# A change to a kernel

A Trainium2 kernel in Tile. Each change is traced through the code before it is run; then its result is given, and at the end why.

## The inputs

From the reference program:

~~~python
D_MODEL = 1024
BATCH = 1
SEQ = 1024
DEPTH = 1
CHUNK = 64
WIDTH_A = D_MODEL // 2
HEAD_DIM_A = 128
N_HEADS_A = WIDTH_A // HEAD_DIM_A
CONV_K = 4
WIDTH_B = D_MODEL - WIDTH_A
HEAD_DIM_B = 64
N_HEADS_B = WIDTH_B // HEAD_DIM_B
IDX_HEADS = 8
IDX_DIM = 64
TOPK_KEYS_MAX = 256
Q_BLOCK = 128
REL_BUCKETS = 32
REL_MAX_DIST = 1024
N_EXPERTS = 32
TOP_K = 4
D_FF_EXPERT = 1024
SWIGLU_ALPHA = 1.702
SWIGLU_LIMIT = 7.0
MOE_BLOCK = 128
EPS = 1e-6
IN_SPLITS = (3 * WIDTH_A, WIDTH_A, N_HEADS_A, N_HEADS_A, 3 * WIDTH_B, IDX_HEADS * IDX_DIM, IDX_DIM, IDX_HEADS)
D_IN = 3 * WIDTH_A + WIDTH_A + 2 * N_HEADS_A + 3 * WIDTH_B + IDX_HEADS * IDX_DIM + IDX_DIM + IDX_HEADS
kernel_name = "hybrid_gdn_dsa_moe_block"
_drawn_inputs = setup_inputs
def setup_inputs(seed: int = 0) -> dict:
    key = jax.random.key(seed)
    ks = jax.random.split(key, 24)
    f32 = jnp.float32
    nrm = lambda k, shape, s: jax.random.normal(k, shape, f32) * s
    D = D_MODEL
    return {
        'x': nrm(ks[0], (BATCH, SEQ, D), 1.0),
        'c': nrm(ks[1], (BATCH, D), 1.0),
        'rel_bias': nrm(ks[2], (REL_BUCKETS, N_HEADS_B), 0.5),
        'mod_w': nrm(ks[3], (DEPTH, D, 6 * D), 0.5 * D ** -0.5),
        'mod_b': nrm(ks[4], (DEPTH, 6 * D), 0.02),
        'norm_mix_w': 1.0 + nrm(ks[5], (DEPTH, D), 0.02),
        'norm_ffn_w': 1.0 + nrm(ks[6], (DEPTH, D), 0.02),
        'w_in': nrm(ks[7], (DEPTH, D, D_IN), D ** -0.5),
        'conv_w': nrm(ks[8], (DEPTH, CONV_K, 3 * WIDTH_A), 0.5),
        'a_log': jnp.log(jax.random.uniform(ks[9], (DEPTH, N_HEADS_A), f32, 1.0, 16.0)),
        'dt_bias': nrm(ks[10], (DEPTH, N_HEADS_A), 0.1),
        'gdn_norm_w': 1.0 + nrm(ks[11], (DEPTH, HEAD_DIM_A), 0.02),
        'q_norm_w': 1.0 + nrm(ks[12], (DEPTH, HEAD_DIM_B), 0.02),
        'k_norm_w': 1.0 + nrm(ks[13], (DEPTH, HEAD_DIM_B), 0.02),
        'w_out': nrm(ks[14], (DEPTH, D, D), D ** -0.5),
        'router_w': nrm(ks[15], (DEPTH, D, N_EXPERTS), D ** -0.5),
        'router_b': nrm(ks[16], (DEPTH, N_EXPERTS), 0.01),
        'w1': nrm(ks[17], (DEPTH, N_EXPERTS, D, 2 * D_FF_EXPERT), D ** -0.5),
        'b1': nrm(ks[18], (DEPTH, N_EXPERTS, 2 * D_FF_EXPERT), 0.02),
        'w2': nrm(ks[19], (DEPTH, N_EXPERTS, D_FF_EXPERT, D), D_FF_EXPERT ** -0.5),
        'b2': nrm(ks[20], (DEPTH, N_EXPERTS, D), 0.02),
    }
def setup_inputs(seed=0):
    import zlib
    import numpy as np
    out = dict(_drawn_inputs(seed))
    spreads = {}
    factors = {'rel_bias': 3.423,
     'norm_mix_w': 5.654,
     'norm_ffn_w': 12.367,
     'a_log': 3.345,
     'dt_bias': 8.0,
     'gdn_norm_w': 8.0,
     'q_norm_w': 8.0,
     'k_norm_w': 8.0,
     'router_b': 27.218,
     'b1': 27.709,
     'b2': 64.0}
    for name, (base, spread) in spreads.items():
        noise = np.random.default_rng([zlib.crc32(name.encode()), seed]).standard_normal(out[name].shape)
        drawn = base * np.exp(spread * noise) if base else spread * noise
        out[name] = __import__('jax').numpy.asarray(drawn.astype(out[name].dtype))
    for name, factor in factors.items():
        out[name] = (out[name] * factor).astype(out[name].dtype)
    return out
~~~

## The kernel

This version passes the check below. Parts that the changes do not touch are left out, as marked.

~~~python
import math
from contextlib import ExitStack
import ml_dtypes
import numpy as np
import concourse.bass as bass
import concourse.tile as tile
from concourse import mybir
from concourse.masks import make_identity
F32 = mybir.dt.float32
F32R = mybir.dt.float32r
BF = mybir.dt.bfloat16
I32 = mybir.dt.int32
AF = mybir.ActivationFunctionType
ALU = mybir.AluOpType
AX = mybir.AxisListType
PSUM = bass.MemoryType.PSUM
DRAM = bass.MemoryType.DRAM
P = 128
T = 1024
D = 1024
NT = T // P
KD = D // P
NH_A = 4
NH_B = 8
NE = 32
# ... lines 26 to 29 left out
ALPHA = 1.702
ITER = 12
STOP = None
LAG2 = 2
# ... lines 34 to 43 stand in the diff
def prepare(x, c, rel_bias, mod_w, mod_b, norm_mix_w, norm_ffn_w, w_in, conv_w, a_log, dt_bias,
            gdn_norm_w, q_norm_w, k_norm_w, w_out, router_w, router_b, w1, b1, w2, b2):
    f = lambda t: np.ascontiguousarray(np.asarray(t))
    A = {}
    A['x'] = f(x).reshape(T, D)
# ... lines 49 to 93 left out
        same = (r >> (k + 1)) == (c >> (k + 1))
# ... lines 95 to 97 left out
def bcast_rows(ap, n, off=0, parts=P):
    return bass.AP(tensor=ap.tensor, offset=ap.offset + off, ap=[[0, parts], [1, n]])
def mix(*streams):
    st = [[iter(g), n, 0] for g, n in streams]
# ... lines 102 to 111 left out
    for _ in stream:
        pass
class K:
    def __init__(self, nc, tc, A, out, dbg):
        self.nc, self.tc, self.A, self.out, self.dbg = nc, tc, A, out, dbg
        self.es = ExitStack()
# ... lines 118 to 120 left out
    def build(self):
        nc, tc, A = self.nc, self.tc, self.A
        with ExitStack() as es:
            self.cp = cp = es.enter_context(tc.tile_pool(name="const", bufs=1))
            self.dr = es.enter_context(tc.tile_pool(name="dram", bufs=1, space=DRAM))
            self.ident = cp.tile([P, P], F32, name="ident")
# ... lines 127 to 134 left out
            self.dQK = dt("dQK", [8, P, T])
            self.dV = dt("dV", [T, 512])
            self.dM = dt("dM", [4, D])
# ... lines 138 to 144 stand in the diff
                    self.lin = self.mp.tile([P, NT, 32], F32, name="lin")
                    self.masks = [self.mp.tile([P, P * (i + 1)], BF, name=f"mask{i}") for i in range(NT)]
                    em.enter_context(self.phase1())
                    yp = es.enter_context(self.pool("yT"))
# ... lines 149 to 156 left out
    def pool(self, name, bufs=1, **kw):
        return self.tc.tile_pool(name=name, bufs=bufs, reuse_waits="tile", **kw)
    def split(self, raw, hi, lo):
        nc = self.nc
        nc.scalar.copy(hi, raw)
        nc.vector.tensor_tensor(lo, raw, hi, op=ALU.subtract)
    def mm3(self, ps, xh, xl, yh, yl, n=KD):
# ... lines 164 to 168 left out
    def phase1(self):
        nc, tc, A = self.nc, self.tc, self.A
        with ExitStack() as es:
# ... lines 172 to 200 left out
                ps = pmm.tile([P, 512], F32, name="mm")
# ... lines 202 to 223 left out
                r = raw.tile([P, KD, 256], F32, name="raw")
                nc.sync.dma_start(r[:, :, :n], src)
                wh = wp.tile([P, KD, 256], F32R, name="wh")
                wl = wp.tile([P, KD, 256], F32R, name="wl")
# ... lines 228 to 251 left out
                ps = pmm.tile([P, 512], F32, name="mm")
# ... lines 253 to 258 left out
                ps = pmm.tile([P, 512], F32, name="mm")
# ... lines 260 to 265 left out
            sm = kp.tile([P, T], F32, name="narrow")
# ... lines 267 to 269 left out
                    ps = pmm.tile([P, 512], F32, name="mm")
# ... lines 271 to 287 left out
            pl = pmm.tile([P, 512], F32, name="mm")
# ... lines 289 to 345 left out
                    ps = pmm.tile([P, 512], F32, name="mm")
# ... lines 347 to 350 left out
            def square(sq, u, *rest):
# ... lines 352 to 357 left out
                waiting.append((sh, sl) + rest)
# ... lines 359 to 479 left out
        nc.vector.tensor_scalar(v, ss, scale, EPS, op0=ALU.mult, op1=ALU.add)
        nc.vector.tensor_scalar(y, v.bitcast(I32), 1, None, op0=ALU.logical_shift_right)
# ... lines 482 to 500 left out
    def topk(self, sc, st):
        nc, tc = self.nc, self.tc
        NB = 6
        lo, mx, dl, mid, cnt, half, ex, up, need = (st.tile([P, NB], F32, name=n, bufs=1) for n in
                                                    ("lo", "mx", "dl", "mid", "cnt", "half", "ex", "up", "need"))
# ... lines 506 to 515 left out
        def count(b, at):
            nc.vector.tensor_scalar(one()[:, :P * (b + 1)], sc[b], at[:, b - 2:b - 1], 0.0, op0=ALU.is_ge, op1=ALU.add,
                                    accum_out=cnt[:, b - 2:b - 1])
# ... lines 519 to 584 left out
        nc.vector.tensor_reduce(exm, self.ex, axis=AX.X, op=ALU.max)
# ... lines 586 to 599 left out
        nc, tc, A = self.nc, self.tc, self.A
# ... lines 601 to 607 left out
                bank = lambda: self.pg.tile([P, 512], F32, name="mm")
# ... lines 609 to 624 left out
        nc, A = self.nc, self.A
# ... lines 626 to 646 left out
        nc.scalar.activation(e, t, AF.Exp, scale=-1.0)
# ... lines 648 to 650 left out
        same = gp.tile([P, NT, NH_A], I32, name="gsame")
        nc.vector.tensor_scalar(same, u, 0.0, None, op0=ALU.is_equal)
# ... lines 653 to 665 left out
        blk = gp.tile([P, P], F32, name="gblk")
# ... lines 667 to 671 left out
        self.blk = blk
        nc.gpsimd.affine_select(cum, blk, pattern=[[1, P]], compare_op=ALU.is_ge, fill=0.0, base=0, channel_multiplier=-1)
        nc.gpsimd.affine_select(one, blk, pattern=[[-1, P]], compare_op=ALU.is_gt, fill=0.0, base=0, channel_multiplier=1)
# ... lines 675 to 679 left out
        ps = psum.tile([P, 512], F32, name="mm")
# ... lines 681 to 688 left out
        pr = psum.tile([P, 512], F32, name="mm")
# ... lines 690 to 700 left out
        ps = psum.tile([P, 512], F32, name="mm")
# ... lines 702 to 722 left out
        nc.gpsimd.affine_select(self.id16, self.id16, pattern=[[1, 16], [-1, 16]], compare_op=ALU.not_equal, fill=1.0, base=0,
                                channel_multiplier=0)
    def turns(self, gp, name, shape, n, bufs):
        return (gp if n % bufs else self.ep).tile(shape, F32, name=f"{name}{n % bufs}", bufs=1)
    def gdn_pre(self, gp, n, d, bank):
        nc, ep = self.nc, self.ep
        h, half = divmod(n, 2)
# ... lines 730 to 732 left out
        if True:
# ... lines 734 to 789 left out
            WQ = self.turns(gp, "WQ", [P, 4, 2, P], n, 3)
# ... lines 791 to 794 left out
    def gdn_solve(self, gp, n, q):
        nc, A, pg = self.nc, self.A, self.pg
        (h, half), rr = divmod(n, 2), n % 2
        flat = lambda t: t.rearrange("p a b -> p (a b)")
        bank = lambda: pg.tile([P, 512], F32, name="mm")
# ... lines 800 to 807 left out
        src = self.dA[h, half]
# ... lines 809 to 823 left out
        if True:
# ... lines 825 to 845 left out
            U = big("U", 2)
# ... lines 847 to 860 left out
        h, half = divmod(n, 2)
        bank = lambda: pg.tile([P, 512], F32, name="mm")
# ... lines 863 to 898 left out
        h, half = divmod(n, 2)
# ... lines 900 to 912 left out
            ps = pg.tile([P, 512], F32, name="mm")
# ... lines 914 to 919 left out
        nc, A = self.nc, self.A
# ... lines 921 to 925 left out
        pair = self.pairs[j]
# ... lines 927 to 948 left out
        src = self.dT[2 * j + e]
        nc.sync.dma_start(Tb, bass.AP(tensor=src.tensor, offset=src.offset + 127, ap=[[TLEN - 1, P], [1, T]]))
        pair[e] = Sq, K2, Tb
        yield
    def dsa_values(self, dp, j):
        pair = self.pairs[j]
# ... lines 955 to 958 left out
    def dsa(self, dp):
# ... lines 960 to 962 left out
        behind = []
        turned = []
        blocks = [(h, b) for h in range(NH_B) for b in range(NT)]
# ... lines 966 to 968 left out
            L = dp.tile([P, T], F32, name="L", bufs=LAG + 2)
# ... lines 970 to 973 left out
        for at, (h, b) in enumerate(blocks + [(None, None)] * (LAG + LAG2)):
# ... lines 975 to 1000 left out
            if len(behind) == LAG or behind and h is None:
                pL = behind[0].pop("L")
                PT = []
                pb = behind[0]["b"]
                for j0 in range(0, pb + 1, 4):
                    nj = min(4, pb + 1 - j0)
                    ps = self.pt.tile([P, 512], F32, name="tr")
                    for t in range(nj):
                        nc.tensor.transpose(ps[:, t * P:(t + 1) * P], pL[:, (j0 + t) * P:(j0 + t + 1) * P], self.ident)
                    PT.append(dp.tile([P, 4, P], F32, name="PT", bufs=PTB))
# ... lines 1011 to 1013 left out
            if len(turned) > LAG2 or turned and h is None:
                PT, q = turned.pop(0)
                pj, pe, pb, pv, pyo, pr = (q[n] for n in ("j", "e", "b", "v", "yo", "r"))
                po = self.pt.tile([P, 512], F32, name="tr")
# ... lines 1018 to 1020 left out
                if pe == 1 and pb % 4 == 3:
                    ps = self.pt.tile([P, 512], F32, name="tr")
                    for t in range(4):
                        nc.tensor.transpose(ps[:, t * P:(t + 1) * P], pyo[:, pb - 3 + t].rearrange("p e d -> p (e d)"), self.ident)
                    nc.scalar.copy(self.yT[:, 4 + pj, P * (pb - 3):P * (pb + 1)], ps)
            if h is not None:
                behind.append(dict(j=j, e=e, b=b, v=v, yo=yo, L=L, r=mx[:, 4:5]))
# ... lines 1028 to 1047 stand in the diff
            pmm = es.enter_context(self.pool("p3mm", 2, space=PSUM))
            pbig = es.enter_context(self.pool("p3big", 2, space=PSUM))
            self.rings()
            wo = list(zip(self.hi, self.lo))
            wo += [tuple(hp.tile([P, 2, 512], F32R, name=f"{n}{i}") for n in ("wohi", "wolo")) for i in range(NW, 8)]
# ... lines 1053 to 1058 left out
            it32 = hp.tile([P, NE], F32, name="it32")
            nc.gpsimd.iota(it32, pattern=[[1, NE]], base=0, channel_multiplier=0, allow_small_or_imprecise_dtypes=True)
            before = hp.tile([P, P], BF, name="before")
            onesb = hp.tile([P, P], BF, name="onesb")
# ... lines 1063 to 1068 stand in the diff
                c = slice(i * P, (i + 1) * P)
                yh = st.tile([P, KD, P], F32R, name="yh")
                yl = st.tile([P, KD, P], F32R, name="yl")
                self.split(self.yT[:, :, c], yh, yl)
# ... lines 1073 to 1084 left out
            nf = st.tile([P, D], F32, name="x2", bufs=3)
# ... lines 1086 to 1088 left out
            self.g2b = g2b = self.wp.tile([P, D], F32, name="g2b")
# ... lines 1090 to 1092 left out
            c0 = hp.tile([P, NE], F32, name="c0")
# ... lines 1094 to 1099 left out
                pg = pmm.tile([P, 512], F32, name="x2T")
# ... lines 1101 to 1106 left out
                    pb = pmm.tile([P, 512], F32, name="x2T")
# ... lines 1108 to 1111 left out
            for i in range(NT):
# ... lines 1113 to 1120 left out
                if i == 0:
                    nc.scalar.dma_start(g2b, bcast_rows(self.dM, D, 3 * D))
                    b2f = st.tile([P, D], F32, name="x2", bufs=3)[:96]
# ... lines 1124 to 1128 left out
                    pc = pmm.tile([P, 512], F32, name="mm")
                    for k in range(KD):
                        nc.tensor.matmul(pc[:, :NE], cT[:, 0, k:k + 1].to_broadcast([P, P]), rw[:, k], start=(k == 0), stop=(k == KD - 1))
                    nc.vector.tensor_tensor(c0, c0, pc[:, :NE], op=ALU.add)
                    rws = hp.tile([P, KD, NE], F32, name="rws")
                    nc.gpsimd.tensor_tensor(rws, rw, cT[:, 1, :, None].to_broadcast([P, KD, NE]), op=ALU.mult)
# ... lines 1135 to 1141 stand in the diff
                top = ExitStack()
                if i == NT - 1:
                    top.enter_context(tc.high_priority(200))
                x2 = st.tile([P, D], F32, name="x2", bufs=3)
                hT = st.tile([P, KD, P], F32, name="hT2", bufs=1)
                for q in range(2):
# ... lines 1148 to 1150 left out
                    pt = pmm.tile([P, 512], F32, name="x2T")
# ... lines 1152 to 1168 left out
                pl = pmm.tile([P, 512], F32, name="mm")
# ... lines 1170 to 1175 left out
                i8 = st.tile([P, 8], mybir.dt.uint32, name="ri8")
                nc.vector.max(m8, lg)
# ... lines 1178 to 1184 stand in the diff
                nc.vector.tensor_reduce(M, E4.rearrange("p k n -> p n k"), axis=AX.X, op=ALU.add)
                Mb = st.tile([P, NE], BF, name="rMb")
                nc.vector.tensor_copy(Mb, M)
                pp_ = pmm.tile([P, 512], F32, name="mm")
                nc.tensor.matmul(pp_[:, :NE], before, Mb, start=True, stop=False)
                nc.tensor.matmul(pp_[:, :NE], onesb, mtot, start=False, stop=True)
                mt = st.tile([P, NE], BF, name="mtot2")
                nc.vector.tensor_tensor(mt, mtot, Mb, op=ALU.add)
                mtot = mt
# ... lines 1194 to 1223 stand in the diff
    def rings(self):
        wp = self.wp
        self.lo = [wp.tile([P, 2, 512], F32R, name=f"lo{i}") for i in range(2)]
        self.raw = [wp.tile([P, 4, 512], F32, name=f"raw{i}") for i in range(4)]
        self.hi = [wp.tile([P, 2, 512], F32R, name=f"hi{i}") for i in range(NW)]
        self.lo += [wp.tile([P, 2, 512], F32R, name=f"lo{i}") for i in range(2, NW)]
# ... lines 1230 to 1233 left out
    def moe_consts(self, st):
        nc, A, wp = self.nc, self.A, self.wp
        nc.gpsimd.tensor_scalar(self.g2b, self.g2b, 1.0 / ALPHA, None, op0=ALU.mult)
        self.bias = wp.tile([P, 1024], F32R, name="bias")
        self.sel = wp.tile([P, 2, NE], F32R, name="sel")
        for c in range(4):
            b = st.tile([P, 256], F32, name="braw", bufs=1)
            s = slice(256 * c, 256 * c + 256)
            for r in range(4):
                c0 = 1024 * (r // 2) + 256 * c
# ... lines 1244 to 1248 left out
        sel = st.tile([P, 2, NE], F32, name="selr", bufs=1)
# ... lines 1250 to 1253 left out
        self.c7 = wp.tile([P, 2], F32, name="c7")
        nc.gpsimd.memset(self.c7[:, 0:1], 7.0)
        nc.gpsimd.memset(self.c7[:, 1:2], 7.0 * ALPHA)
    def split_ring(self, g):
# ... lines 1258 to 1403 stand in the diff
            pt = self.ptr.tile([P, 512], F32, name="tr")
            for k in range(4):
                nc.tensor.transpose(pt[:, k * P:(k + 1) * P], xg[:, (4 * q + k) * P:(4 * q + k + 1) * P], self.ident)
            p4 = pt.rearrange("p (a b) -> p a b", a=4)
            nc.scalar.copy(xT[:, 0, 4 * q:4 * q + 4], p4)
            nc.vector.tensor_tensor(xT[:, 1, 4 * q:4 * q + 4], p4, xT[:, 0, 4 * q:4 * q + 4], op=ALU.subtract)
    def transpose_half(self, xg, xT):
        nc = self.nc
        pt = self.ptr.tile([P, 512], F32, name="tr")
        for k in range(KD):
            nc.tensor.transpose(pt[:, k * 64:(k + 1) * 64], xg[0:64, k * P:(k + 1) * P], self.ident[0:64, 0:64])
# ... lines 1415 to 1508 stand in the diff
    import concourse.tile as _tile
    from concourse import mybir as _mybir
# ... lines 1511 to 1521 left out
~~~

## The check

Each version is built for the chip and then run in the instruction-level simulator with its race detector on. The run must end, and the outputs must be finite and agree with the reference within bounds. A version can fail by a data race, a semaphore race, a deadlock, NaN or inf, wrong values, a read of memory that it has not written, or a refusal by the build. The simulator fills memory that was never written with NaN and refuses most reads of bytes that still belong to an earlier tile. Tile gives a tile its slot at its first write; tiles of one tag take their slots in the order in which the code first writes them, while other ready work may be reordered; a deadlock over slots is found when the kernel is built. The race detector takes semaphore waits and drains, with what follows from them, as order. Queue order serves between TensorE's matmuls and transposes, except in the row-tile case below; on another engine it does not order a compute instruction's write after an earlier compute instruction's read, whatever the distance. It also counts as data races, when nothing orders them, two engines on one PSUM bank and 32-partition quadrant, reads included; two matmuls from different row tiles of one tiling mode into one bank and quadrant; and two Pool instructions in which different Q7 cores both read or both write the same 16 partitions, the cores being counted from each operand's start partition. A wait on an engine's compute instruction covers its earlier compute instructions. Most reads of SBUF or PSUM bytes last written under another tensor's name are refused, padding included.

## Change 1, to the kernel above

~~~diff
--- before.py
+++ after.py
@@ -34,10 +34,9 @@
 PTB = 5
 LAG = 1
 ROWS = T + P
-NI = 4
 NS = 12
 KEEP = 1
-NR, NW, LOOK = 10, 5, 4
+NR, NW, LOOK = 10, 7, 5
 def col_order():
     qkv_a, z, b, a, qkv_b, qi, ki, wi = np.split(np.arange(4176), np.cumsum([1536, 512, 4, 4, 1536, 512, 64]))
     return qkv_a, z, b, a, qkv_b, qi, ki, wi
@@ -138,7 +137,8 @@
             self.dS = dt("dS", [24, T])
             self.dRQ = dt("dRQ", [24, T])
             self.dGC = dt("dGC", [NH_A, T])
-            self.dH = dt("dH", [ROWS, D])
+            self.dH = dt("dH", [T, D])
+            self.dL = dt("dL", [P * NE * 8, 2], I32)
             if True:
                 with ExitStack() as em:
                     self.mp = em.enter_context(self.pool("mixc", side="right"))
@@ -1028,20 +1028,9 @@
             yield
     def phase3(self):
         nc, tc, A, pp = self.nc, self.tc, self.A, self.pp
-        self.posm = pp.tile([P, NT, NE], F32, name="posm")
-        self.R = R = pp.tile([P, NT, NE, 6], BF, name="R")
-        self.slot = pp.tile([P, 256], BF, name="slot")
-        self.pidx = pp.tile([P, 2], F32, name="pidx")
         self.cnt = pp.tile([P, NE], I32, name="cnt")
-        self.ga = [[pp.tile([P, 1], F32, name=f"ga{b}{i}") for i in range(NI)] for b in range(2)]
-        self.ix = [[pp.tile([P, 1], I32, name=f"ix{b}{i}") for i in range(NI)] for b in range(2)]
-        nc.gpsimd.iota(self.slot, pattern=[[1, 256]], base=0, channel_multiplier=0, allow_small_or_imprecise_dtypes=True)
-        nc.gpsimd.iota(self.pidx[:, 0:1], pattern=[[0, 1]], base=T, channel_multiplier=1, allow_small_or_imprecise_dtypes=True)
-        nc.gpsimd.iota(self.pidx[:, 1:2], pattern=[[0, 1]], base=0, channel_multiplier=-1, allow_small_or_imprecise_dtypes=True)
-        nc.gpsimd.memset(R[:, :, :, 2], 1.0)
-        for i in range(NT):
-            nc.gpsimd.memset(R[:, i, :, 0], float(i * P - T))
-            nc.gpsimd.iota(R[:, i, :, 1], pattern=[[0, NE]], base=0, channel_multiplier=1, allow_small_or_imprecise_dtypes=True)
+        self.ga0 = pp.tile([P, 1], F32, name="ga0")
+        self.ix0 = pp.tile([P, 1], I32, name="ix0")
         with ExitStack() as es:
             hp = es.enter_context(self.pool("p3h", 1))
             st = es.enter_context(self.pool("p3s", 2))
@@ -1063,6 +1052,23 @@
             nc.gpsimd.memset(onesb, 1.0)
             nc.gpsimd.affine_select(before, onesb, pattern=[[1, P]], compare_op=ALU.is_gt, fill=0.0, base=0, channel_multiplier=-1)
             oh0 = hp.tile([P, NT, P], BF, name="oh0")
+            pos0 = hp.tile([P, NT], F32, name="pos0")
+            R0 = hp.tile([P, NT, 6], BF, name="R0")
+            slot = hp.tile([P, P], BF, name="slot")
+            pidx = hp.tile([P, 2], F32, name="pidx")
+            tok = hp.tile([P, NT], I32, name="tok")
+            nc.gpsimd.iota(slot, pattern=[[1, P]], base=0, channel_multiplier=0, allow_small_or_imprecise_dtypes=True)
+            nc.gpsimd.iota(pidx[:, 0:1], pattern=[[0, 1]], base=T, channel_multiplier=1, allow_small_or_imprecise_dtypes=True)
+            nc.gpsimd.iota(pidx[:, 1:2], pattern=[[0, 1]], base=0, channel_multiplier=-1, allow_small_or_imprecise_dtypes=True)
+            nc.gpsimd.iota(tok, pattern=[[P, NT]], base=0, channel_multiplier=1)
+            nc.gpsimd.memset(R0[:, :, 2], 1.0)
+            for i in range(NT):
+                nc.gpsimd.memset(R0[:, i, 0:1], float(i * P - T))
+                nc.gpsimd.iota(R0[:, i, 1:2], pattern=[[0, 1]], base=0, channel_multiplier=1, allow_small_or_imprecise_dtypes=True)
+            free = st.tile([P, D], F32, name="x2", bufs=3).bitcast(I32)[:, 0:16 * NE].rearrange("p (e c) -> p e c", c=2)
+            nc.gpsimd.iota(free[:, :, 0], pattern=[[0, NE * 8]], base=T, channel_multiplier=1)
+            nc.gpsimd.memset(free[:, :, 1], 0)
+            nc.gpsimd.dma_start(self.dL.rearrange("(p e) c -> p e c", p=P), free)
             mtot = hp.tile([P, NE], BF, name="mtot")
             nc.gpsimd.memset(mtot, 0.0)
             def project(i):
@@ -1135,7 +1141,6 @@
                 if i == 2:
                     zrow = st.tile([P, D], F32, name="x2", bufs=3)
                     nc.gpsimd.memset(zrow, 0.0)
-                    nc.gpsimd.dma_start(self.dH[T:ROWS], zrow)
                     nc.gpsimd.dma_start(self.out[T:ROWS], zrow)
                 if i == 3:
                     self.moe_consts(st)
@@ -1178,7 +1183,7 @@
                 nc.vector.max_index(i8, m8, lg)
                 f8 = st.tile([P, 4], F32, name="rf8")
                 nc.vector.tensor_copy(f8, i8[:, 0:4])
-                E4 = st.tile([P, 4, NE], F32, name="rE4", bufs=1)
+                E4 = st.tile([P, 4, NE], F32, name="rE4", bufs=2)
                 nc.vector.tensor_tensor(E4, it32[:, None, :].to_broadcast([P, 4, NE]), f8[:, :, None].to_broadcast([P, 4, NE]),
                                         op=ALU.is_equal)
                 M = st.tile([P, NE], F32, name="rM", bufs=1)
@@ -1194,30 +1199,54 @@
                 gt = st.tile([P, 6], F32, name="rgt")
                 nc.vector.tensor_scalar(gt[:, 4:5], m8[:, 0:1], -1.0, None, op0=ALU.mult)
                 nc.scalar.activation(gt[:, 0:4], m8[:, 0:4], AF.Exp, bias=gt[:, 4:5], accum_out=gt[:, 5:6])
-                E = st.tile([P, NE], F32, name="rE", bufs=1)
-                nc.vector.scalar_tensor_tensor(E, pp_[:, :NE], 1.0, M, op0=ALU.add, op1=ALU.mult)
-                nc.vector.tensor_scalar(self.posm[:, i], E, -1.0, None, op0=ALU.add)
-                self.placed = nc.vector.tensor_scalar(oh0[:, i], self.slot[:, :P], self.posm[:, i, 0:1], None, op0=ALU.is_equal)
+                E = st.tile([P, 1], F32, name="rE", bufs=1)
+                nc.vector.scalar_tensor_tensor(E, pp_[:, 0:1], 1.0, M[:, 0:1], op0=ALU.add, op1=ALU.mult)
+                nc.vector.tensor_scalar(pos0[:, i:i + 1], E, -1.0, None, op0=ALU.add)
+                self.placed = nc.vector.tensor_scalar(oh0[:, i], slot, pos0[:, i:i + 1], None, op0=ALU.is_equal)
                 nc.vector.reciprocal(gt[:, 5:6], gt[:, 5:6])
-                nc.vector.tensor_scalar(gt[:, 0:4], gt[:, 0:4], gt[:, 5:6], None, op0=ALU.mult)
-                nc.vector.tensor_tensor(E4, E4, gt[:, 0:4, None].to_broadcast([P, 4, NE]), op=ALU.mult)
+                pair = st.tile([P, 4, 2], I32, name="pair", bufs=3)
+                gates = pair.bitcast(F32)[:, :, 1]
+                nc.vector.tensor_scalar(gates, gt[:, 0:4], gt[:, 5:6], None, op0=ALU.mult)
+                Eg = st.tile([P, 4, NE], F32, name="rE4", bufs=2)
+                nc.vector.tensor_tensor(Eg, E4, gates[:, :, None].to_broadcast([P, 4, NE]), op=ALU.mult)
                 G3 = st.tile([P, 3, NE], F32, name="rG", bufs=3)
-                G = G3[:, 0]
-                nc.vector.tensor_reduce(G, E4.rearrange("p k n -> p n k"), axis=AX.X, op=ALU.add)
+                nc.vector.tensor_reduce(G3[:, 0], Eg.rearrange("p k n -> p n k"), axis=AX.X, op=ALU.add)
+                rest = st.tile([P, 1], F32, name="rest", bufs=1)
+                G = G3[:, 0, 0:1]
+                for k in range(3):
+                    nc.vector.tensor_copy(R0[:, i, 3 + k:4 + k], G)
+                    if k < 2:
+                        nc.vector.tensor_tensor(rest, G, R0[:, i, 3 + k:4 + k], op=ALU.subtract)
+                        G = rest
+                nc.vector.tensor_copy(pair[:, :, 0], tok[:, i:i + 1].to_broadcast([P, 4]))
+                pos = st.tile([P, 2, 4], F32, name="rpos", bufs=1)
+                high = st.tile([P, 4], I32, name="rhigh", bufs=1)
+                dest = st.tile([P, 4], I32, name="rdest", bufs=3)
+                nc.vector.tensor_tensor(E4, E4, pp_[:, None, :NE].to_broadcast([P, 4, NE]), op=ALU.mult)
+                nc.vector.tensor_reduce(pos[:, 0], E4, axis=AX.X, op=ALU.add)
+                nc.vector.tensor_copy(high, pos[:, 0])
+                nc.vector.tensor_scalar(high, high, 7, None, op0=ALU.logical_shift_right)
+                nc.vector.tensor_scalar(f8, f8, 8.0, None, op0=ALU.mult)
+                nc.vector.scalar_tensor_tensor(pos[:, 1], pos[:, 0], 256.0, f8, op0=ALU.mult, op1=ALU.add)
+                nc.vector.scalar_tensor_tensor(dest, high, -32767.0, pos[:, 1], op0=ALU.mult, op1=ALU.add)
                 nc.vector.tensor_copy(G3[:, 1:3], G3[:, 0:1].to_broadcast([P, 2, NE]))
-                rest = st.tile([P, NE], F32, name="rest", bufs=1)
-                for k in range(3):
-                    nc.vector.tensor_copy(R[:, i, :, 3 + k], G)
-                    if k < 2:
-                        nc.vector.tensor_tensor(rest, G, R[:, i, :, 3 + k], op=ALU.subtract)
-                        G = rest
+                def enter(pair=pair, dest=dest):
+                    for k in range(4):
+                        nc.gpsimd.indirect_dma_start(out=self.dL[:, :], out_offset=bass.IndirectOffsetOnAxis(ap=dest[:, k:k + 1], axis=0),
+                                                     in_=pair[:, k], in_offset=None)
+                if i < NT - 1:
+                    enter()
                 behind.append((i, x2, G3))
             pc = pmm.tile([P, 512], F32, name="x2T")
             nc.tensor.matmul(pc[:, :NE], onesb, mtot, start=True, stop=True)
             nc.vector.tensor_copy(self.cnt, pc[:, :NE])
             self.dump('cnt', lambda d: d[:, :], self.cnt)
             self.st = st
-            self.slots(self.posm[:, :, 0], R[:, :, 0], [(self.ga[0][0], self.ix[0][0])], oh0=oh0, eng=nc.vector, pool=(pmm, "x2T"))
+            self.slots(oh0, R0, pidx, pmm)
+            self.xg = [pp.tile([P, D], F32, name="xg0")]
+            nc.vector.memset(self.xg[0], 0.0)
+            self.gather(self.xg[0], self.ix0)
+            enter()
             with tc.issue_after(self.found[0].ins), tc.issue_after(self.found[1].ins):
                 for t in behind:
                     finish(*t)
@@ -1258,146 +1287,146 @@
         self.split(self.raw[g // 2 % NR][:, 2 * (g % 2):2 * (g % 2) + 2], self.hi[g % NW], self.lo[g % NW])
     def phase4(self):
         nc, tc, A, pp = self.nc, self.tc, self.A, self.pp
+        ET = mybir.EngineType
         with ExitStack() as es:
             wp = es.enter_context(self.pool("moe_x"))
-            self.st = st = es.enter_context(self.pool("moe_s", 2))
-            self.pmm = es.enter_context(self.pool("moe_mm", 5, space=PSUM))
-            self.ptr = es.enter_context(self.pool("moe_tr", 3, space=PSUM))
+            self.st = st = es.enter_context(self.pool("moe_s", 1))
+            self.pb = [es.enter_context(self.pool(f"moe_m{b}", 3, space=PSUM)) for b in range(2)]
+            self.ptr = es.enter_context(self.pool("moe_tr", 2, space=PSUM))
             self.raw += [wp.tile([P, 4, 512], F32, name=f"raw{i}") for i in range(8, NR)]
             for g in range(8, NR):
                 fetched = self.fetch(g)
-            self.xg = [[wp.tile([P, D], F32, name=f"xg{b}{i}") for i in range(2 - b)] for b in range(2)]
-            self.xT = [wp.tile([P, 2, KD, P], F32R, name=f"xT{i}") for i in range(2)]
+            self.L = wp.tile([P, NE, 8, 2], I32, name="L")
+            nc.gpsimd.dma_start(self.L, self.dL.rearrange("(p e b) c -> p e b c", p=P, e=NE))
+            self.xT = wp.tile([P, 2, KD, P], F32R, name="xT")
             self.y0 = wp.tile([P, D], F32, name="y0")
+            self.xg.append(wp.tile([P, D], F32, name="xg1"))
+            nc.gpsimd.memset(self.xg[1], 0.0)
+            y1 = wp.tile([P, D], F32, name="y1")
+            nc.gpsimd.memset(y1, 0.0)
             self.selh = wp.tile([P, 2, P], F32R, name="selh")
             nc.gpsimd.memset(self.selh.bitcast(F32), 0.0)
+            cf = st.tile([P, NE], F32, name="cf")
+            pf = st.tile([P, NE], F32, name="pf")
+            path = wp.tile([P, NE], I32, name="path")
+            nc.vector.tensor_copy(cf, self.cnt)
+            nc.vector.tensor_scalar(pf, cf, P + 0.5, None, op0=ALU.is_ge)
+            nc.vector.tensor_scalar(cf, cf, P + 64.5, None, op0=ALU.is_ge)
+            nc.vector.tensor_tensor(path, pf, cf, op=ALU.add)
             def split(g):
                 if g < 2 * NE * NS:
                     self.split_ring(g)
                     if g % 2:
                         self.fetch(g // 2 + NR)
-            def first(e):
+            gates = self.L.bitcast(F32)
+            ix = lambda b, e: self.L[:, e, b, 0:1] if b or e else self.ix0
+            ga = lambda b, e: gates[:, e, b, 1:2] if b or e else self.ga0
+            def gather(b, e):
                 if e < NE:
-                    self.slots(self.posm[:, :, e], self.R[:, :, e], [(self.ga[b][e % NI], self.ix[b][e % NI]) for b in range(2)])
-                    self.gather(self.xg[0][e % 2], self.ix[0][e % NI])
-            counts = {}
-            def count(e):
-                if e not in counts:
-                    counts[e] = nc.values_load(self.cnt[0:1, e:e + 1], min_val=0, max_val=T)
-                return counts[e]
-            def more(e):
-                if e < NE:
-                    with tc.If(count(e) > P):
-                        self.gather(self.xg[1][0], self.ix[1][e % NI])
-            def turn(e):
-                if e < NE:
-                    self.transpose_x(self.xg[0][e % 2], self.xT[e % 2])
-            lists = lambda e: [(self.ga[b][e % NI], self.ix[b][e % NI]) for b in range(2)]
-            self.gather(self.xg[0][0], self.ix[0][0])
+                    self.gather(self.xg[b], ix(b, e))
+            def path_of(e):
+                return [nc.values_load(path[0:1, e:e + 1], engines=on, min_val=0, max_val=2)
+                        for on in ((ET.PE,), (ET.PE, ET.Activation, ET.DVE), (ET.Pool,))]
             with tc.issue_after(self.found[1].ins), tc.issue_after(fetched.ins):
                 for g in range(LOOK):
                     split(g)
-            turn(0)
-            with tc.If(count(0) > P):
-                self.slots(self.posm[:, :, 0], self.R[:, :, 0], lists(0)[1:], off=P, eng=nc.vector)
-                self.gather(self.xg[1][0], self.ix[1][0])
+            self.transpose_x(self.xg[0], self.xT)
+            gather(0, 1)
+            gather(1, 0)
+            paths = path_of(0)
             for e in range(NE):
-                v = count(e)
-                if e + 1 < NE:
-                    count(e + 1)
-                def ahead(c):
-                    if c == 2:
-                        first(e + 2)
-                    elif c == 0 and e == 0:
-                        first(1)
-                        more(1)
-                def body(second):
-                    blocks = [(P, self.xT[e % 2], self.ga[0][e % NI], self.ix[0][e % NI],
-                               lambda h: self.sel[:, h, e:e + 1].to_broadcast([P, P]), self.y0)]
-                    if second:
-                        xT = st.tile([P, 2, KD, P], F32R, name="xT1", bufs=1)
-                        if second == P:
-                            self.transpose_x(self.xg[1][0], xT)
-                            pick = blocks[0][4]
-                        else:
-                            xT = xT.rearrange("p a b c -> p (a b) c")[:, 0:KD]
-                            self.transpose_half(self.xg[1][0], xT)
-                            for h in range(2):
-                                nc.scalar.copy(self.selh[:, h, 0:64], self.sel[:, h, e:e + 1].to_broadcast([P, 64]))
-                            pick = lambda h: self.selh[:, h]
-                        blocks.append((second, xT, self.ga[1][e % NI], self.ix[1][e % NI], pick, st.tile([P, D], F32, name="y1", bufs=1)))
-                    if e:
-                        more(e + 1)
-                    self.expert(blocks, lambda g: (self.hi[(2 * e * NS + g) % NW], self.lo[(2 * e * NS + g) % NW]),
-                                lambda g: split(2 * e * NS + g + LOOK), ahead, lambda: turn(e + 1))
-                with tc.If(v > P) as some:
-                    with tc.If(v > P + 64) as many:
-                        body(P)
-                    with many.Else():
-                        body(64)
-                with some.Else():
-                    body(0)
-            cm = st.tile([P, 1], I32, name="cm", bufs=1)
-            cf = st.tile([P, NE], F32, name="cf", bufs=1)
+                alone, together, pool = paths
+                paths = path_of(e + 1) if e + 1 < NE else None
+                pick = lambda h: self.sel[:, h, e:e + 1].to_broadcast([P, P])
+                wt = lambda g: (self.hi[(2 * e * NS + g) % NW], self.lo[(2 * e * NS + g) % NW])
+                first = Block(self, 0, P, self.xg[0], self.xT, pick, ga(0, e), self.y0)
+                xT1 = st.tile([P, 2, KD, P], F32R, name="xT1")
+                both = Block(self, 1, P, self.xg[1], xT1, pick, ga(1, e), y1)
+                half = both.half(lambda h: self.selh[:, h])
+                for s in range(NS):
+                    for part in range(2):
+                        split(2 * (e * NS + s) + part + LOOK)
+                    if s == 2:
+                        gather(1, e + 1)
+                    if s == 10 and e + 1 < NE:
+                        self.transpose_x(self.xg[0], self.xT)
+                        gather(0, e + 2)
+                    first.room(s)
+                    both.room(s)
+                    half.same(both)
+                    first.piece(s, wt)
+                    first.behind(s)
+                    value = together if s in (0, 1, 3, 5, 7, 9, 11) else alone
+                    with tc.If(value > 0):
+                        with tc.If(value > 1) as many:
+                            if s == 0:
+                                self.transpose_x(self.xg[1], xT1)
+                            both.piece(s, wt)
+                            both.behind(s)
+                        with many.Else():
+                            if s == 0:
+                                self.transpose_half(self.xg[1], half.X)
+                                for h in range(2):
+                                    nc.scalar.copy(self.selh[:, h, 0:64], self.sel[:, h, e:e + 1].to_broadcast([P, 64]))
+                            half.piece(s, wt)
+                            half.behind(s)
+                self.add_rows(self.y0, ix(0, e), P)
+                with tc.If(pool > 0):
+                    self.add_rows(y1, ix(1, e), P)
+            cm = st.tile([P, 1], I32, name="cm")
+            cf = st.tile([P, NE], F32, name="cf")
             nc.vector.tensor_copy(cf, self.cnt)
             nc.vector.tensor_reduce(cf[:, 0:1], cf, axis=AX.X, op=ALU.max)
             nc.vector.tensor_copy(cm, cf[:, 0:1])
             vm = nc.values_load(cm[0:1, 0:1], min_val=0, max_val=T)
-            pcol = st.tile([P, NT], F32, name="pcol", bufs=1)
-            rcol = st.tile([P, NT, 6], BF, name="rcol", bufs=1)
-            bcol = st.tile([P, 2], F32R, name="bcol", bufs=1)
-            ccol = st.tile([P, 1], I32, name="ccol", bufs=1)
+            bcol = st.tile([P, 2], F32R, name="bcol")
+            ccol = st.tile([P, 1], I32, name="ccol")
+            lcol = st.tile([P, 8, 2], I32, name="lcol")
             with tc.If(vm > 2 * P):
                 with tc.For_i(0, NE, 1) as e:
                     nc.vector.tensor_copy(ccol, self.cnt[:, bass.ds(e, 1)])
-                    nc.vector.tensor_copy(pcol, self.posm[:, :, bass.ds(e, 1)].rearrange("p a b -> p (a b)"))
-                    nc.vector.tensor_copy(rcol, self.R[:, :, bass.ds(e, 1), :].rearrange("p a b c -> p a (b c)"))
+                    nc.vector.tensor_copy(lcol, self.L[:, bass.ds(e, 1)].rearrange("p a b c -> p (a b) c"))
                     nc.vector.tensor_copy(bcol, self.sel.bitcast(F32)[:, :, bass.ds(e, 1)].rearrange("p a b -> p (a b)"))
                     v = nc.values_load(ccol[0:1, 0:1], min_val=0, max_val=T)
                     for b in range(2, NT):
                         with tc.If(v > b * P):
-                            nc.vector.tensor_scalar(pcol, pcol, -float(2 * P if b == 2 else P), None, op0=ALU.add)
-                            ga, ix, xg, xT = self.ga[0][0], self.ix[0][0], self.xg[0][0], self.xT[0]
-                            self.slots(pcol, rcol, [(ga, ix)])
-                            self.gather(xg, ix)
-                            self.transpose_x(xg, xT)
+                            self.gather(self.xg[0], lcol[:, b, 0:1])
+                            self.transpose_x(self.xg[0], self.xT)
                             def load(g):
                                 s = g // 2
-                                if g % 2 == 0:
-                                    src = A['w1'][bass.ds(e, 1), s] if s < 8 else A['w2'][bass.ds(e, 1), s - 8]
-                                    nc.sync.dma_start(self.raw[s % NR], src.rearrange("o p k c -> p (o k) c"))
-                                self.split_ring(g)
+                                if g < 2 * NS:
+                                    if g % 2 == 0:
+                                        src = A['w1'][bass.ds(e, 1), s] if s < 8 else A['w2'][bass.ds(e, 1), s - 8]
+                                        nc.sync.dma_start(self.raw[s % NR], src.rearrange("o p k c -> p (o k) c"))
+                                    self.split_ring(g)
                             for g in range(LOOK):
                                 load(g)
-                            self.expert([(P, xT, ga, ix, lambda h: bcol[:, h:h + 1].to_broadcast([P, P]), self.y0)],
-                                        lambda g: (self.hi[g % NW], self.lo[g % NW]),
-                                        lambda g: load(g + LOOK) if g + LOOK < 2 * NS else None, lambda c: None, lambda: None)
-    def slots(self, posm, R, out, off=0, oh0=None, eng=None, pool=None):
+                            blk = Block(self, 0, P, self.xg[0], self.xT, lambda h: bcol[:, h:h + 1].to_broadcast([P, P]),
+                                        lcol.bitcast(F32)[:, b, 1:2], self.y0)
+                            for s in range(NS):
+                                for part in range(2):
+                                    load(2 * s + part + LOOK)
+                                blk.room(s)
+                                blk.piece(s, lambda g: (self.hi[g % NW], self.lo[g % NW]))
+                                blk.behind(s)
+                            self.add_rows(self.y0, lcol[:, b, 0:1], P)
+    def slots(self, oh, R, pidx, pool):
         nc, st = self.nc, self.st
-        eng = eng or nc.gpsimd
-        nb = len(out)
-        pool, name = pool or (self.ptr, "tr")
-        po = [pool.tile([P, 512], F32, name=name) for _ in out]
+        po = pool.tile([P, 512], F32, name="x2T")
         for i in range(NT):
-            if oh0 is None:
-                oh = st.tile([P, 2 * P], BF, name="oh", bufs=NT)
-                eng.tensor_scalar(oh[:, :nb * P], self.slot[:, off:off + nb * P], posm[:, i:i + 1], None, op0=ALU.is_equal)
-            else:
-                oh = oh0[:, i]
-            for b in range(nb):
-                mm = nc.tensor.matmul(po[b][:, 0:6], oh[:, b * P:(b + 1) * P], R[:, i], start=(i == 0), stop=(i == NT - 1))
-        s6 = st.tile([P, 2, 8], F32, name="s6")
-        for b in range(nb):
-            nc.scalar.copy(s6[:, b, 0:6], po[b][:, 0:6])
-        for b, (ga, ix) in enumerate(out):
-            t = s6[:, b]
-            eng.tensor_scalar(t[:, 6:7], t[:, 2:3], self.pidx[:, 1:2], self.pidx[:, 0:1], op0=ALU.mult, op1=ALU.add)
-            eng.tensor_scalar(ix, t[:, 0:1], t[:, 1:2], t[:, 6:7], op0=ALU.add, op1=ALU.add)
-            last = eng.tensor_scalar(ga, t[:, 3:4], t[:, 4:5], t[:, 5:6], op0=ALU.add, op1=ALU.add)
+            mm = nc.tensor.matmul(po[:, 0:6], oh[:, i], R[:, i], start=(i == 0), stop=(i == NT - 1))
+        t = st.tile([P, 8], F32, name="s6")
+        nc.scalar.copy(t[:, 0:6], po[:, 0:6])
+        nc.vector.tensor_scalar(t[:, 6:7], t[:, 2:3], pidx[:, 1:2], pidx[:, 0:1], op0=ALU.mult, op1=ALU.add)
+        nc.vector.tensor_scalar(self.ix0, t[:, 0:1], t[:, 1:2], t[:, 6:7], op0=ALU.add, op1=ALU.add)
+        last = nc.vector.tensor_scalar(self.ga0, t[:, 3:4], t[:, 4:5], t[:, 5:6], op0=ALU.add, op1=ALU.add)
         self.found = mm, last
     def gather(self, xg, ix):
         self.nc.gpsimd.indirect_dma_start(out=xg, out_offset=None, in_=self.dH[:, :],
-                                          in_offset=bass.IndirectOffsetOnAxis(ap=ix[:, :1], axis=0))
+                                          in_offset=bass.IndirectOffsetOnAxis(ap=ix, axis=0), bounds_check=T - 1, oob_is_err=False)
+    def add_rows(self, y, ix, z):
+        self.nc.gpsimd.indirect_dma_start(out=self.out[:, :], out_offset=bass.IndirectOffsetOnAxis(ap=ix[:z], axis=0),
+                                          in_=y[:z], in_offset=None, compute_op=ALU.add)
     def transpose_x(self, xg, xT):
         nc = self.nc
         for q in range(2):
@@ -1415,94 +1444,97 @@
         p8 = pt.rearrange("p (a b) -> p a b", a=KD)
         nc.scalar.copy(xT[:, :, 0:64], p8)
         nc.vector.tensor_tensor(xT[:, :, 64:128], p8, xT[:, :, 0:64], op=ALU.subtract)
-    def expert(self, blocks, wt, step, ahead, tail):
-        nc, st = self.nc, self.st
-        nb = range(len(blocks))
-        size = [b[0] for b in blocks]
-        act = {}
-        aT = [st.tile([P, 2, KD, P], F32R, name=f"aT{b}", bufs=1) for b in nb]
-        aT = [t if size[b] == P else t.rearrange("p a b c -> p (a b) c")[:, 0:KD] for b, t in enumerate(aT)]
-        def mms(b, ps, X, s, quarter, first, last):
-            wh, wl = wt(s)
-            mm = lambda l, r, start, stop: nc.tensor.matmul(ps, l, r, start=start, stop=stop, skip_group_check=True)
+class Block:
+    def __init__(self, k, b, z, xg, X, pick, ga, y):
+        self.k, self.b, self.z, self.X, self.pick, self.ga, self.y = k, b, z, X, pick, ga, y
+        self.ps, self.acts = None, {}
+        self.aT = k.st.tile([P, 2, KD, P], F32R, name=f"aT{b}")
+    def half(self, pick):
+        h = object.__new__(Block)
+        h.__dict__.update(self.__dict__)
+        narrow = lambda t: t.rearrange("p a b c -> p (a b) c")[:, 0:KD]
+        h.z, h.X, h.aT, h.pick = 64, narrow(self.X), narrow(self.aT), pick
+        return h
+    def same(self, other):
+        self.ps, self.acts = other.ps, other.acts
+    def room(self, s):
+        k = self.k
+        bank = lambda: k.pb[self.b].tile([P, 512], F32, name=f"m{self.b}")
+        if s < 8 and s % 2 == 0:
+            self.ps = bank()
+        elif s < 8:
+            self.acts[s // 2] = k.st.tile([P, 256], F32, name=f"act{self.b}", bufs=2)
+        elif s == 8:
+            self.ps = [bank()]
+        elif s == 9:
+            self.ps = self.ps + [bank()]
+    def piece(self, s, wt):
+        nc, z = self.k.nc, self.z
+        if s < 8:
+            ps, X, h = self.ps, self.X, s % 2
+            if h == 0:
+                c0 = 512 * (s // 2)
+                nc.tensor.matmul(ps, self.pick(c0 // 1024), self.k.bias[:, c0 % 1024:c0 % 1024 + 512], start=True, stop=False,
+                                 skip_group_check=True)
+            first = False
+        else:
+            ps, X, h = self.ps[s % 2], self.aT, (s - 8) // 2
+            first = h == 0
+        mm = lambda l, r, start, stop: nc.tensor.matmul(ps, l, r, start=start, stop=stop, skip_group_check=True)
+        for part in range(2):
+            wh, wl = wt(2 * s + part)
             for j in range(2):
-                k = 2 * quarter + j
-                begin, end = first and j == 0, last and j == 1
-                if size[b] == P:
+                k = 4 * h + 2 * part + j
+                begin, end = first and part == 0 and j == 0, h == 1 and part == 1 and j == 1
+                if z == P:
                     mm(X[:, 0, k], wh[:, j], begin, False)
                     mm(X[:, 0, k], wl[:, j], False, False)
                     mm(X[:, 1, k], wh[:, j], False, end)
                 else:
                     mm(X[:, k], wh[:, j], begin, False)
                     mm(X[:, k], wl[:, j], False, end)
-        def bank(b, c0):
-            ps = self.pmm.tile([P, 512], F32, name="mm")
-            h, c0 = divmod(c0, 1024)
-            nc.tensor.matmul(ps, blocks[b][4](h), self.bias[:, c0:c0 + 512], start=True, stop=False, skip_group_check=True)
+    def behind(self, s):
+        if s in (1, 3, 5, 7):
+            self.act(s // 2)
+        if s in (3, 5, 7, 9):
+            self.turn((s - 3) // 2)
+        if s == 11 or s == 10 and self.b == 0:
+            for q in range(2):
+                if self.b or q == s - 10:
+                    self.result(q)
+    def whole(self, ps):
+        k = self.k
+        if self.z == P:
             return ps
-        def whole(b, ps):
-            if size[b] == P:
-                return ps
-            u = st.tile([64, 512], F32, name="uh", bufs=1)
-            nc.scalar.copy(u, ps[64:128])
-            nc.vector.tensor_tensor(u, ps[0:64], u, op=ALU.add)
-            return u
-        def act_T(c):
-            for b in nb:
-                z = size[b]
-                pt = self.ptr.tile([P, 512], F32, name="tr")
-                for k in range(2):
-                    nc.tensor.transpose(pt[:, k * z:(k + 1) * z], act[c, b][:z, k * P:(k + 1) * P], self.ident[:z, :z])
-                p2 = pt[:, 0:2 * z].rearrange("p (a b) -> p a b", a=2)
-                k = slice(2 * c, 2 * c + 2)
-                hi, lo = (aT[b][:, 0, k], aT[b][:, 1, k]) if z == P else (aT[b][:, k, 0:64], aT[b][:, k, 64:128])
-                nc.scalar.copy(hi, p2)
-                nc.vector.tensor_tensor(lo, p2, hi, op=ALU.subtract)
-        for c in range(4):
-            ps = [bank(b, 512 * c) for b in nb]
-            for quarter in range(4):
-                step(4 * c + quarter)
-                for b in nb:
-                    mms(b, ps[b], blocks[b][1], 4 * c + quarter, quarter, False, quarter == 3)
-                if quarter == 1 and c > 1:
-                    act_T(c - 2)
-            for b in nb:
-                z = size[b]
-                u = whole(b, ps[b])
-                ug, ul = u[:, 0:256], u[:, 256:512]
-                a = st.tile([P, 256], F32, name=f"act{b}", bufs=2)
-                r = a[:z]
-                nc.scalar.activation(r, ug, AF.Relu, bias=self.c7[:z, 0:1], scale=-1.0)
-                nc.scalar.activation(r, r, AF.Silu, bias=self.c7[:z, 1:2], scale=-ALPHA)
-                nc.vector.tensor_scalar(ul, ul, 7.0, -7.0, op0=ALU.min, op1=ALU.max)
-                nc.vector.scalar_tensor_tensor(r, ul, 1.0, r, op0=ALU.add, op1=ALU.mult)
-                act[c, b] = a
-            ahead(c)
-        y = [b[5] for b in blocks]
-        ps = {}
-        for half in range(2):
-            for q in range(2):
-                s = 8 + 2 * half + q
-                if half == 0:
-                    ps[q] = [self.pmm.tile([P, 512], F32, name="mm") for b in nb]
-                for part in range(2):
-                    step(2 * s + part)
-                    for b in nb:
-                        mms(b, ps[q][b], aT[b], 2 * s + part, 2 * half + part, half + part == 0, half + part == 2)
-                if half == 1:
-                    for b in nb:
-                        z = size[b]
-                        c = slice(512 * q, 512 * q + 512)
-                        nc.vector.scalar_tensor_tensor(y[b][:z, c], whole(b, ps[q][b])[:z], blocks[b][2][:z], self.g2b[:z, c],
-                                                       op0=ALU.mult, op1=ALU.mult)
-                if s < 10:
-                    act_T(s - 6)
-                if s == 9:
-                    tail()
-        for b in nb:
-            z = size[b]
-            nc.gpsimd.indirect_dma_start(out=self.out[:, :], out_offset=bass.IndirectOffsetOnAxis(ap=blocks[b][3][:z, :1], axis=0),
-                                         in_=y[b][:z], in_offset=None, compute_op=ALU.add)
+        u = k.st.tile([64, 512], F32, name="uh")
+        k.nc.scalar.copy(u, ps[64:128])
+        k.nc.vector.tensor_tensor(u, ps[0:64], u, op=ALU.add)
+        return u
+    def act(self, c):
+        k, z = self.k, self.z
+        nc = k.nc
+        u = self.whole(self.ps)
+        ug, ul = u[:, 0:256], u[:, 256:512]
+        r = self.acts[c][:z]
+        nc.scalar.activation(r, ug, AF.Relu, bias=k.c7[:z, 0:1], scale=-1.0)
+        nc.scalar.activation(r, r, AF.Silu, bias=k.c7[:z, 1:2], scale=-ALPHA)
+        nc.vector.tensor_scalar(ul, ul, 7.0, -7.0, op0=ALU.min, op1=ALU.max)
+        nc.vector.scalar_tensor_tensor(r, ul, 1.0, r, op0=ALU.add, op1=ALU.mult)
+    def turn(self, c):
+        k, z, aT = self.k, self.z, self.aT
+        nc = k.nc
+        pt = k.ptr.tile([P, 512], F32, name="tr")
+        for j in range(2):
+            nc.tensor.transpose(pt[:, j * z:(j + 1) * z], self.acts[c][:z, j * P:(j + 1) * P], k.ident[:z, :z])
+        p2 = pt[:, 0:2 * z].rearrange("p (a b) -> p a b", a=2)
+        j = slice(2 * c, 2 * c + 2)
+        hi, lo = (aT[:, 0, j], aT[:, 1, j]) if z == P else (aT[:, j, 0:64], aT[:, j, 64:128])
+        nc.scalar.copy(hi, p2)
+        nc.vector.tensor_tensor(lo, p2, hi, op=ALU.subtract)
+    def result(self, q):
+        k, z = self.k, self.z
+        c = slice(512 * q, 512 * q + 512)
+        k.nc.vector.scalar_tensor_tensor(self.y[:z, c], self.whole(self.ps[q])[:z], self.ga[:z], k.g2b[:z, c], op0=ALU.mult, op1=ALU.mult)
 def kernel(**inputs):
     import numpy as _np
     import concourse.bacc as _bacc
~~~

### Trace

1. Hunks in order.
- Constants: `NI` goes; `NW` 5→7, `LOOK` 4→5; `NR` stays 10.
- DRAM: `dH` shrinks to `[T, D]`; new `dL` `[32768, 2]` I32.
- `phase3` head: `posm`, `R`, `slot`, `pidx` and the `ga`/`ix` lists leave `pp`; `ga0`, `ix0` come in.
- New `hp` tiles `pos0`, `R0`, `slot`, `pidx`, `tok`; an `x2` tile `free` fills `dL`.
- The zero rows of `dH` go.
- `rE4` gets two slots.
- Routing: `pair`, `dest`, `high`, `pos`; four scatters per tile into `dL`; `xg0` zeroed and gathered.
- `phase4`: `moe_s` bufs 1; PSUM pools 3+3+2; `L` loaded from `dL`; `path`; an `If` pair per step `s`; `gather` gets a bounds check.
- `expert` becomes `Block`.

2. Row index into `dL`. `dest = high*(-32767) + pos*256 + 8e`. With `pos = 128b + p` this is `32768b + 256p + 8e - 32767b = 256p + 8e + b`, the `(p e b)` layout that `L` reads. For e=3, pos=130: 33280+24-32767 = 537 = 2·256+24+1. The largest term, 1023·256+248, lies below 2^24. `high` is I32 in and out of the shift. Each (expert, position) pair is unique, so no scatter repeats an index.

3. Initial `dL`. `free` is 512 I32 columns, viewed `[P,256,2]`: an iota writes `T+p` to column 0 and a memset writes 0 to column 1, and both lie before the DMA. Empty slots therefore carry index T+p and gate 0. `gather` skips them through `bounds_check=T - 1`. `add_rows` sends them to `out[T:ROWS]`, which `zrow` still zeroes. Skipped rows keep zeros from the `xg` memsets or earlier finite rows.

4. New Pool neighbours. The iotas and memsets on `pidx`, `R0` and `free` all start at partition 0 and span 128, so the same Q7 core holds the same 16 partitions each time.

5. `rE4` slots. `E4` and `Eg` are live together, two slots. `Eg` reads `E4` before `E4` is overwritten by the product with `pp_`, which has one PSUM input. `pp_` is read only by VectorE.

6. Last tile. `enter()` after the loop is the closure of i=7, with its own `pair` and `dest` bound as defaults. The `L` load reads `dL` after it, as a tracked read of the same tile. Expert 0 block 0 uses `ix0`/`ga0`, written in `slots` before `gather`.

7. Weight ring. At step s the splits of g=2s+5 and 2s+6 are traced first, and the pieces then read g=2s and 2s+1. Slots mod 7: 2s+5 ≡ 2s-2 and 2s+6 ≡ 2s-1, both last read at s-1. For e=0, s=0: writes to slots 5, 6, reads of 0, 1. For s=1: writes to 0, 1, reads of 2, 3. For e=31, s=9: g=767 is split and 768 is cut by `g < 2 * NE * NS`. Seven slots fit exactly. In `phase3`, `wo` adds `range(7, 8)` and still holds eight pairs.

8. Gather order. `gather(1, e + 1)` at s=2 overwrites `xg[1]` after its transpose in the `If` of s=0. At s=10 `transpose_x` rewrites `xT`, last read at s=7, and then `gather(0, e + 2)` refills `xg[0]`. `add_rows(self.y0, ix(0, e))` reads `L`, which nothing rewrites.

9. PSUM counts. Banks: 3+3+2 = 8. `m0` per expert: s=0,2,4,6,8,9; the two tiles of s=8 and s=9 live to s=10 and s=11, beside at most one other. `act(c)` at s=2c+1 writes `acts[c]`; `turn(c)` at s=2c+3 follows `act(c+1)`, so two are live with `bufs=2`. `turn(2)` (s=7) precedes s=8, which reads k=0..3; `turn(3)` (s=9) precedes s=10, which reads k=4..7. `start` falls on s=8, 9 and `stop` on s=10, 11.

10. Engines inside each `If`. `alone` is loaded on PE only and is used at s=2,4,6,8,10. For b=1, `behind(10)` tests `s == 11 or (s == 10 and self.b == 0)`, which is false, so those bodies hold matmuls only. The `together` steps hold PE, ScalarE and VectorE work: the transposes with `split`-style copies, `selh`, `act`, `turn`, `result`. The `pool` block holds one GpSimd DMA. The engine sets match the bodies. `engines=` is new to the printed code; its handling is not printed.

11. Tiles first written inside an `If`. `both.room(s)` creates `m1` and `act1` tiles outside, as do `xT1` and `aT1`. Their first writes lie inside a conditional block (for `m1` in `both.piece`/`half.piece`), and later accesses lie in other blocks: the `m1` bank of s=0 is written again at s=1, the bank of s=8 at s=10 and read at s=11. Does a skipped branch leave a read of stale bytes? All of these accesses are guarded by the same `path` value, so they run or are skipped together. With path 1, `half` writes `X[:, 0:8, 0:128]` and reads only that view; `pick` reads `selh`, whose upper 64 columns stay zero. A slot is given at the first write, here inside a block; with three `m1` slots the earlier holder's last access is at least two steps back and outside the current block, so no cycle shows. `xT1`, `aT1` (one slot each) wait on expert e-1's blocks only.

12. `y1`. It is zeroed once, and `half.result` writes rows 0..63, but `add_rows(y1, ix(1, e), P)` adds all 128. After a `both` expert, rows 64..127 hold old results. Under path 1 the count is at most 192, so slots 64..127 of block 1 hold T+p and land in the spare rows. The values are finite and real rows are untouched.

13. `cf`. The tag has one slot; the first `cf` is last read by the add into `path`, long before the second is written. The add of two F32 inputs into I32 gives 0, 1 or 2.

14. SBUF, per partition. Gains: four ring tiles 16 KiB, less two `wo` pairs 16 KiB in `hp` during phase 3; `xg0` 4 KiB in `pp`; `L` 2 KiB. Losses: `posm` 1, `R` 3, `slot` 0.5 KiB; in phase 4 one `xT` 8 KiB, two `xg` 8 KiB against `xg0`, `oh` 4 KiB; `y1` only changes pool. Phase 4 comes to about 16+2+4+4-12-8-4-4.5, slightly negative. Phase 3 is level within about 1 KiB. The total cannot be formed from the printed lines.

15. Overflow loop. It runs when a count exceeds 256; the mean is 128, and the scaled router terms can skew it. `nc.vector.tensor_copy(lcol, L[ds(e)])` is I32 to I32 and carries gate bit patterns near 0x3E800000, above 2^24. The Trainium skill, "VectorE: DVE Perf Modes", states that integer operands are converted to fp32 and exact only below 2^24. If this copy passes through fp32, the loss is at most 32 to 64 units in the last place, about 1e-5 relative on a gate; indices stay exact. `load` follows the ring arithmetic of step 7.

16. Weighing. No traced line gives a certain fault. The open risks are at build: the per-engine `If` values and tiles whose life spans several conditional blocks, then space. The riskiest new access is the full-height scatter of `y1`, closed by `iota(free[:, :, 0], ..., base=T, channel_multiplier=1)`. The forecast is a pass, with a build refusal or slot deadlock as the next likeliest outcome.

Verdict before the run: it passes the check (chance of passing: 62 in 100).

### Result

The version passed the check. It also gave the right result on a Trainium2 chip.

## Why change 1 passed

A near version deadlocked:

~~~text
DeadlockException: Deadlock detected!
Tile act1_10906 (needed by I-10928, BassTileConditionalBlock from kernel.py::1359) is waiting for a slot of tag 'act1' (without tag= or offset=, a tile's tag is its name) of pool 'moe_s' (bufs=2); all of that tag's slots are held by act1_10703, act1_10806.
Tile act0_11020 (needed by I-11034, InstActivation from kernel.py::1521) is waiting for a slot of tag 'act0' (without tag= or offset=, a tile's tag is its name) of pool 'moe_s' (bufs=2); all of that tag's slots are held by act0_10805, act0_10905.
If the tiles on a line above must be live at the same time, raise bufs= for their tag or give some of them another tag.
[cut]
~~~

From that version to this one:

~~~diff
--- before.py
+++ after.py
@@ -1303,4 +1303,6 @@
             self.xg.append(wp.tile([P, D], F32, name="xg1"))
             nc.gpsimd.memset(self.xg[1], 0.0)
+            y1 = wp.tile([P, D], F32, name="y1")
+            nc.gpsimd.memset(y1, 0.0)
             self.selh = wp.tile([P, 2, P], F32R, name="selh")
             nc.gpsimd.memset(self.selh.bitcast(F32), 0.0)
@@ -1339,5 +1341,4 @@
                 wt = lambda g: (self.hi[(2 * e * NS + g) % NW], self.lo[(2 * e * NS + g) % NW])
                 first = Block(self, 0, P, self.xg[0], self.xT, pick, ga(0, e), self.y0)
-                y1 = st.tile([P, D], F32, name="y1")
                 xT1 = st.tile([P, 2, KD, P], F32R, name="xT1")
                 both = Block(self, 1, P, self.xg[1], xT1, pick, ga(1, e), y1)
@@ -1496,9 +1497,6 @@
         if s in (1, 3, 5, 7):
             self.act(s // 2)
-        if s in (5, 7):
-            self.turn((s - 5) // 2)
-        if s == 9:
-            self.turn(2)
-            self.turn(3)
+        if s in (3, 5, 7, 9):
+            self.turn((s - 3) // 2)
         if s == 11 or s == 10 and self.b == 0:
             for q in range(2):
~~~

The tightest place is the two-slot activation ring: `k.st.tile([P, 256], F32, name=f"act{self.b}", bufs=2)`. The message states the rule: a tag's tiles that must be live together need that many slots, and a new tile waits while others hold them all. A holder frees its slot once its last access has run; one written before an `If` and read inside it keeps its slot until that `If` ends. `act(c)` first writes `acts[c]` at s=2c+1, and `turn(c)` is its last reader.

In the near version `if s in (5, 7): self.turn((s - 5) // 2)` put `turn(0)` at s=5, in the step where `act(2)` writes the third tile while `acts[0]` and `acts[1]` hold both slots. For block 1, both calls lie inside one `tc.If`, which is scheduled as a unit. The block needed the third `act1` slot before it could run the `turn(0)` that frees one. That matches `act1_10906`, needed by a `BassTileConditionalBlock`, with two holders. The `act0` wait is likely a consequence: `act0_11020` needs `turn(1)` at s=7, which is likely stuck behind the blocked conditional on TensorE.

Here `if s in (3, 5, 7, 9): self.turn((s - 3) // 2)` reads `acts[c]` at s=2c+3. At s=5 the new `acts[2]` takes the slot freed after `turn(0)`, which runs in the block of s=3; at s=7 `acts[3]` takes the one freed after `turn(1)` at s=5. At most two are live, and every freeing read lies in an earlier block.

The trace in hindsight. Step 9 decided it: `turn(c)` at s=2c+3 keeps two `act` tiles live; step 11 applied the earlier-block condition to `m1`, `xT1` and `aT1`, but not to `act1`.

Step 8: `add_rows(self.y0, ix(0, e))` reads `L` only for e > 0; for e=0 `ix` returns `self.ix0`, as step 6 says.

Step 14's sum holds: three old `xg` tiles (12 KiB) against two new (8 KiB) is its 4+4-12 = -4.

Step 15's bound holds: near 0x3E800000 the fp32 spacing is 64, so a pass through fp32 loses fewer than 64 units, and at most 32 if it rounds to nearest.

Steps 10 and 14 rested on unprinted lines; the pass settles both doubts.

To carry over. When tiles of a multi-slot tag are first written inside one conditional block and read in a later one, count the live tiles step by step and check that the read which frees a slot lies in an earlier block than the write which needs it.
